# Memory key/value projection for cross-attention reworked to a token-major layout with wide weight blocks

A Trainium2 kernel in Tile, reviewed for correctness before it was run.

## The reference

~~~python
import math
import jax, jax.numpy as jnp
from jax import lax
import numpy as np
D_MODEL = 1024
BATCH = 1
SEQ = 512
DEPTH = 2
N_EVEN = (DEPTH + 1) // 2
N_ODD = DEPTH // 2
MEM_LEN = 256
NORM_EPS = 1e-6
MLA_HEADS = 8
MLA_NOPE = 64
MLA_ROPE = 32
MLA_QK = MLA_NOPE + MLA_ROPE
MLA_V = 64
MLA_Q_RANK = 384
MLA_KV_RANK = 256
ROPE_BASE = 10000.0
Q_BLOCK = 128
RW_HEADS = 8
RW_HEAD = 64
RW_DIM = RW_HEADS * RW_HEAD
RW_DECAY_LORA = 64
RW_AAA_LORA = 64
RW_GATE_LORA = 128
RW_LN_EPS = 64e-5
MLA_IN = MLA_Q_RANK + MLA_KV_RANK + MLA_ROPE
RW_IN = 3 * RW_DIM + RW_DECAY_LORA + RW_AAA_LORA + RW_GATE_LORA
EVEN_IN = MLA_IN + RW_IN
EVEN_MIX = MLA_HEADS * MLA_V + RW_DIM
SSM_INNER = 2 * D_MODEL
SSM_HEAD = 64
SSM_HEADS = SSM_INNER // SSM_HEAD
SSM_GROUPS = 4
SSM_STATE = 128
SSM_CONV = 4
SSM_CHUNK = 256
SSM_CONV_DIM = SSM_INNER + 2 * SSM_GROUPS * SSM_STATE
ODD_IN = SSM_INNER + SSM_CONV_DIM + SSM_HEADS
X_HEADS = 4
X_HEAD = 128
X_DIM = X_HEADS * X_HEAD
FFN_HIDDEN = -((-8 * D_MODEL) // (3 * 256)) * 256
kernel_name = "hybrid_mla_rwkv7_mamba2_memxattn"
def rms_norm(x, g, eps=NORM_EPS):
    xf = x.astype(jnp.float32)
    y = xf * lax.rsqrt(jnp.mean(xf * xf, axis=-1, keepdims=True) + eps)
    return (y * g.astype(jnp.float32)).astype(x.dtype)
def apply_rope(x, positions):
    half = x.shape[-1] // 2
    inv_freq = ROPE_BASE ** (-jnp.arange(half, dtype=jnp.float32) / half)
    ang = positions.astype(jnp.float32)[:, :, None, None] * inv_freq
    cos, sin = jnp.cos(ang), jnp.sin(ang)
    xf = x.astype(jnp.float32)
    x1, x2 = xf[..., :half], xf[..., half:]
    return jnp.concatenate([x1 * cos - x2 * sin, x2 * cos + x1 * sin], axis=-1).astype(x.dtype)
def causal_block_attention(q, k, v):
    b, s, h, dk = q.shape
    nb = s // Q_BLOCK
    scale = dk ** -0.5
    qb = jnp.moveaxis(q.reshape(b, nb, Q_BLOCK, h, dk), 1, 0)
    k_idx = jnp.arange(s)
    def block(args):
        q_blk, blk = args
        scores = jnp.einsum("bqhd,bkhd->bhqk", q_blk, k, preferred_element_type=jnp.float32) * scale
        q_idx = blk * Q_BLOCK + jnp.arange(Q_BLOCK)
        scores = jnp.where(k_idx[None, :] <= q_idx[:, None], scores, -jnp.inf)
        probs = jax.nn.softmax(scores, axis=-1).astype(v.dtype)
        return jnp.einsum("bhqk,bkhd->bqhd", probs, v)
    out = lax.map(block, (qb, jnp.arange(nb)))
    return jnp.moveaxis(out, 0, 1).reshape(b, s, h, v.shape[-1])
def mla_group(p, positions, q_norm, w_uq, kv_norm, w_ukv, q_hnorm, k_hnorm):
    b, s, _ = p.shape
    c_q = rms_norm(p[..., :MLA_Q_RANK], q_norm)
    c_kv = rms_norm(p[..., MLA_Q_RANK:MLA_Q_RANK + MLA_KV_RANK], kv_norm)
    k_rope = p[..., MLA_Q_RANK + MLA_KV_RANK:]
    q = (c_q @ w_uq).reshape(b, s, MLA_HEADS, MLA_QK)
    kv = (c_kv @ w_ukv).reshape(b, s, MLA_HEADS, MLA_NOPE + MLA_V)
    k_nope, v = kv[..., :MLA_NOPE], kv[..., MLA_NOPE:]
    k = jnp.concatenate([k_nope, jnp.broadcast_to(k_rope[:, :, None, :], (b, s, MLA_HEADS, MLA_ROPE))], axis=-1)
    q = rms_norm(q, q_hnorm)
    k = rms_norm(k, k_hnorm)
    q = jnp.concatenate([q[..., :MLA_NOPE], apply_rope(q[..., MLA_NOPE:], positions)], axis=-1)
    k = jnp.concatenate([k[..., :MLA_NOPE], apply_rope(k[..., MLA_NOPE:], positions)], axis=-1)
    return causal_block_attention(q, k, v).reshape(b, s, MLA_HEADS * MLA_V)
def token_shift(p, mu):
    prev = jnp.pad(p, ((0, 0), (1, 0), (0, 0)))[:, :-1]
    return p + (prev - p) * mu
def wkv7_scan(r, w, k, v, a, bb):
    b, s, h, n = r.shape
    xs = tuple(jnp.moveaxis(t.astype(jnp.float32), 1, 0) for t in (r, w, k, v, a, bb))
    def step(state, inp):
        r_t, w_t, k_t, v_t, a_t, b_t = inp
        sa = jnp.einsum("bhvk,bhk->bhv", state, a_t)
        state = state * w_t[:, :, None, :] + sa[..., None] * b_t[:, :, None, :] + v_t[..., None] * k_t[:, :, None, :]
        return state, jnp.einsum("bhvk,bhk->bhv", state, r_t)
    state0 = jnp.zeros((b, h, n, n), jnp.float32)
    _, ys = lax.scan(step, state0, xs)
    return jnp.moveaxis(ys, 0, 1)
def rwkv7_group(p, mu, w0, w2, a0, a2, g2, k_k, k_a, r_k, ln_g, ln_b):
    b, s, _ = p.shape
    p = token_shift(p, mu)
    r = p[..., :RW_DIM]
    k = p[..., RW_DIM:2 * RW_DIM]
    v = p[..., 2 * RW_DIM:3 * RW_DIM]
    o = 3 * RW_DIM
    xw = p[..., o:o + RW_DECAY_LORA]
    o += RW_DECAY_LORA
    xa = p[..., o:o + RW_AAA_LORA]
    o += RW_AAA_LORA
    xg = p[..., o:o + RW_GATE_LORA]
    w_log = -jax.nn.softplus(-(w0 + jnp.tanh(xw) @ w2)) - 0.5
    decay = jnp.exp(-jnp.exp(w_log.astype(jnp.float32)))
    a = jax.nn.sigmoid(a0 + xa @ a2)
    g = jax.nn.sigmoid(xg) @ g2
    heads = lambda t: t.reshape(b, s, RW_HEADS, RW_HEAD)
    kk = heads(k * k_k).astype(jnp.float32)
    kk = kk / jnp.maximum(jnp.sqrt(jnp.sum(kk * kk, axis=-1, keepdims=True)), 1e-12)
    k = k * (1.0 + (a - 1.0) * k_a)
    r_h, k_h, v_h, a_h = heads(r), heads(k), heads(v), heads(a).astype(jnp.float32)
    y = wkv7_scan(r_h, heads(decay), k_h, v_h, -kk, kk * a_h)
    mean = jnp.mean(y, axis=-1, keepdims=True)
    var = jnp.mean(jnp.square(y - mean), axis=-1, keepdims=True)
    y = ((y - mean) * lax.rsqrt(var + RW_LN_EPS)).reshape(b, s, RW_DIM)
    y = (y * ln_g.astype(jnp.float32) + ln_b.astype(jnp.float32)).astype(p.dtype)
    bonus = jnp.sum(r_h * k_h * r_k, axis=-1, keepdims=True) * v_h
    y = y + bonus.reshape(b, s, RW_DIM)
    return y * g
def even_mixer(h, positions, norm, w_in, q_norm, w_uq, kv_norm, w_ukv, q_hnorm, k_hnorm,
               mu, w0, w2, a0, a2, g2, k_k, k_a, r_k, ln_g, ln_b, w_out):
    proj = rms_norm(h, norm) @ w_in
    y_mla = mla_group(proj[..., :MLA_IN], positions, q_norm, w_uq, kv_norm, w_ukv, q_hnorm, k_hnorm)
    y_rw = rwkv7_group(proj[..., MLA_IN:], mu, w0, w2, a0, a2, g2, k_k, k_a, r_k, ln_g, ln_b)
    return jnp.concatenate([y_mla, y_rw], axis=-1) @ w_out
def causal_depthwise_conv(x, w, bias):
    width, c = w.shape
    out = lax.conv_general_dilated(x, w[:, None, :].astype(x.dtype), window_strides=(1,),
                                   padding=((width - 1, 0),),
                                   dimension_numbers=("NWC", "WIO", "NWC"),
                                   feature_group_count=c)
    return out + bias
def ssd_chunked(x, a, b_in, c_in):
    bsz, s, n_heads, head_p = x.shape
    n_groups, n_state = b_in.shape[2], b_in.shape[3]
    e_per = n_heads // n_groups
    L = SSM_CHUNK
    nc = -(-s // L)
    pad = nc * L - s
    padt = lambda t: jnp.pad(t.astype(jnp.float32), ((0, 0), (0, pad)) + ((0, 0),) * (t.ndim - 2))
    xc = padt(x).reshape(bsz, nc, L, n_groups, e_per, head_p)
    ac = padt(a).reshape(bsz, nc, L, n_groups, e_per)
    bc = padt(b_in).reshape(bsz, nc, L, n_groups, n_state)
    cc = padt(c_in).reshape(bsz, nc, L, n_groups, n_state)
    xs = tuple(jnp.moveaxis(t, 1, 0) for t in (xc, ac, bc, cc))
    causal = jnp.tril(jnp.ones((L, L), dtype=bool))[None, :, :, None, None]
    def step(state, inp):
        x_c, a_c, b_c, c_c = inp
        cum = jnp.cumsum(a_c, axis=1)
        seg = cum[:, :, None] - cum[:, None, :]
        decay = jnp.exp(jnp.where(causal, seg, -jnp.inf))
        cb = jnp.einsum("blgn,bsgn->blsg", c_c, b_c)
        y = jnp.einsum("blsg,blsge,bsgep->blgep", cb, decay, x_c)
        y = y + jnp.einsum("blgn,bgepn->blgep", c_c, state) * jnp.exp(cum)[..., None]
        to_end = jnp.exp(cum[:, -1:] - cum)
        state = state * jnp.exp(cum[:, -1])[..., None, None] + jnp.einsum("blgn,blge,blgep->bgepn", b_c, to_end, x_c)
        return state, y
    state0 = jnp.zeros((bsz, n_groups, e_per, head_p, n_state), jnp.float32)
    _, ys = lax.scan(step, state0, xs)
    return jnp.moveaxis(ys, 0, 1).reshape(bsz, nc * L, n_heads, head_p)[:, :s]
def mamba2_mixer(h, norm, w_in, conv_w, conv_b, dt_bias, a_log, d_skip, gnorm, w_out):
    b, s, _ = h.shape
    proj = rms_norm(h, norm) @ w_in
    z = proj[..., :SSM_INNER]
    xbc = proj[..., SSM_INNER:SSM_INNER + SSM_CONV_DIM]
    dt_raw = proj[..., SSM_INNER + SSM_CONV_DIM:]
    xbc = jax.nn.silu(causal_depthwise_conv(xbc, conv_w, conv_b))
    gn = SSM_GROUPS * SSM_STATE
    xs = xbc[..., :SSM_INNER].reshape(b, s, SSM_HEADS, SSM_HEAD)
    b_in = xbc[..., SSM_INNER:SSM_INNER + gn].reshape(b, s, SSM_GROUPS, SSM_STATE)
    c_in = xbc[..., SSM_INNER + gn:].reshape(b, s, SSM_GROUPS, SSM_STATE)
    dt = jax.nn.softplus(dt_raw.astype(jnp.float32) + dt_bias.astype(jnp.float32))
    A = -jnp.exp(a_log.astype(jnp.float32))
    xf = xs.astype(jnp.float32)
    y = ssd_chunked(xf * dt[..., None], dt * A, b_in, c_in)
    y = y + xf * d_skip.astype(jnp.float32)[:, None]
    y = y.reshape(b, s, SSM_INNER) * jax.nn.silu(z.astype(jnp.float32))
    y = y.reshape(b, s, SSM_GROUPS, SSM_INNER // SSM_GROUPS)
    y = y * lax.rsqrt(jnp.mean(y * y, axis=-1, keepdims=True) + NORM_EPS)
    y = (y.reshape(b, s, SSM_INNER) * gnorm.astype(jnp.float32)).astype(h.dtype)
    return y @ w_out
def memory_cross_attention(h, mem, norm_x, norm_mem, wq, wkv, q_hnorm, k_hnorm, wo):
    b, s, _ = h.shape
    m = mem.shape[1]
    q = (rms_norm(h, norm_x) @ wq).reshape(b, s, X_HEADS, X_HEAD)
    kv = (rms_norm(mem, norm_mem) @ wkv).reshape(b, m, 2, X_HEADS, X_HEAD)
    q = rms_norm(q, q_hnorm)
    k = rms_norm(kv[:, :, 0], k_hnorm)
    v = kv[:, :, 1]
    scores = jnp.einsum("bqhd,bmhd->bhqm", q, k, preferred_element_type=jnp.float32) * (X_HEAD ** -0.5)
    probs = jax.nn.softmax(scores, axis=-1).astype(v.dtype)
    out = jnp.einsum("bhqm,bmhd->bqhd", probs, v).reshape(b, s, X_DIM)
    return out @ wo
def swiglu_ffn(h, norm, w13, w2):
    u = rms_norm(h, norm) @ w13
    return (jax.nn.silu(u[..., :FFN_HIDDEN]) * u[..., FFN_HIDDEN:]) @ w2
def setup_inputs(seed: int = 0) -> dict:
    key = jax.random.key(seed)
    ks = iter(jax.random.split(key, 64))
    f32 = jnp.float32
    def nrm(shape, fan_in, scale=1.0):
        return scale * fan_in ** -0.5 * jax.random.normal(next(ks), shape, f32)
    def gain(shape):
        return 1.0 + 0.05 * jax.random.normal(next(ks), shape, f32)
    def unif(shape, lo, hi):
        return jax.random.uniform(next(ks), shape, f32, lo, hi)
    E, O, L = N_EVEN, N_ODD, DEPTH
    x = jax.random.normal(next(ks), (BATCH, SEQ, D_MODEL), f32)
    mem = jax.random.normal(next(ks), (BATCH, MEM_LEN, D_MODEL), f32)
    positions = (jax.random.randint(next(ks), (BATCH, 1), 0, 1024, jnp.int32)
                 + jnp.arange(SEQ, dtype=jnp.int32)[None, :])
    dt0 = jnp.exp(unif((O, SSM_HEADS), math.log(1e-3), math.log(1e-1)))
    return {
        "x": x, "mem": mem, "positions": positions,
        "ev_norm": gain((E, D_MODEL)),
        "ev_w_in": nrm((E, D_MODEL, EVEN_IN), D_MODEL),
        "mla_q_norm": gain((E, MLA_Q_RANK)),
        "mla_w_uq": nrm((E, MLA_Q_RANK, MLA_HEADS * MLA_QK), MLA_Q_RANK),
        "mla_kv_norm": gain((E, MLA_KV_RANK)),
        "mla_w_ukv": nrm((E, MLA_KV_RANK, MLA_HEADS * (MLA_NOPE + MLA_V)), MLA_KV_RANK),
        "mla_q_hnorm": gain((E, MLA_QK)),
        "mla_k_hnorm": gain((E, MLA_QK)),
        "rw_mu": unif((E, RW_IN), 0.0, 1.0),
        "rw_w0": unif((E, RW_DIM), -6.0, -1.0),
        "rw_w2": nrm((E, RW_DECAY_LORA, RW_DIM), RW_DECAY_LORA),
        "rw_a0": 0.1 * jax.random.normal(next(ks), (E, RW_DIM), f32),
        "rw_a2": nrm((E, RW_AAA_LORA, RW_DIM), RW_AAA_LORA),
        "rw_g2": nrm((E, RW_GATE_LORA, RW_DIM), RW_GATE_LORA),
        "rw_k_k": unif((E, RW_DIM), 0.7, 1.0),
        "rw_k_a": unif((E, RW_DIM), 0.8, 1.2),
        "rw_r_k": 0.1 * jax.random.normal(next(ks), (E, RW_HEADS, RW_HEAD), f32),
        "rw_ln_g": gain((E, RW_DIM)),
        "rw_ln_b": 0.02 * jax.random.normal(next(ks), (E, RW_DIM), f32),
        "ev_w_out": nrm((E, EVEN_MIX, D_MODEL), EVEN_MIX),
        "od_norm": gain((O, D_MODEL)),
        "od_w_in": nrm((O, D_MODEL, ODD_IN), D_MODEL),
        "ssm_conv_w": nrm((O, SSM_CONV, SSM_CONV_DIM), SSM_CONV),
        "ssm_conv_b": 0.02 * jax.random.normal(next(ks), (O, SSM_CONV_DIM), f32),
        "ssm_dt_bias": dt0 + jnp.log(-jnp.expm1(-dt0)),
        "ssm_a_log": jnp.log(unif((O, SSM_HEADS), 1.0, 16.0)),
        "ssm_d": gain((O, SSM_HEADS)),
        "ssm_gnorm": gain((O, SSM_INNER)),
        "od_w_out": nrm((O, SSM_INNER, D_MODEL), SSM_INNER),
        "xa_norm_x": gain((L, D_MODEL)),
        "xa_norm_mem": gain((L, D_MODEL)),
        "xa_wq": nrm((L, D_MODEL, X_DIM), D_MODEL),
        "xa_wkv": nrm((L, D_MODEL, 2 * X_DIM), D_MODEL),
        "xa_q_hnorm": gain((L, X_HEAD)),
        "xa_k_hnorm": gain((L, X_HEAD)),
        "xa_wo": nrm((L, X_DIM, D_MODEL), X_DIM),
        "ffn_norm": gain((L, D_MODEL)),
        "ffn_w13": nrm((L, D_MODEL, 2 * FFN_HIDDEN), D_MODEL),
        "ffn_w2": nrm((L, FFN_HIDDEN, D_MODEL), FFN_HIDDEN),
    }
def reference(x, mem, positions,
              ev_norm, ev_w_in, mla_q_norm, mla_w_uq, mla_kv_norm, mla_w_ukv, mla_q_hnorm, mla_k_hnorm,
              rw_mu, rw_w0, rw_w2, rw_a0, rw_a2, rw_g2, rw_k_k, rw_k_a, rw_r_k, rw_ln_g, rw_ln_b, ev_w_out,
              od_norm, od_w_in, ssm_conv_w, ssm_conv_b, ssm_dt_bias, ssm_a_log, ssm_d, ssm_gnorm, od_w_out,
              xa_norm_x, xa_norm_mem, xa_wq, xa_wkv, xa_q_hnorm, xa_k_hnorm, xa_wo,
              ffn_norm, ffn_w13, ffn_w2):
    h = x
    for i in range(DEPTH):
        j = i // 2
        if i % 2 == 0:
            h = h + even_mixer(h, positions, ev_norm[j], ev_w_in[j], mla_q_norm[j], mla_w_uq[j],
                               mla_kv_norm[j], mla_w_ukv[j], mla_q_hnorm[j], mla_k_hnorm[j],
                               rw_mu[j], rw_w0[j], rw_w2[j], rw_a0[j], rw_a2[j], rw_g2[j],
                               rw_k_k[j], rw_k_a[j], rw_r_k[j], rw_ln_g[j], rw_ln_b[j], ev_w_out[j])
        else:
            h = h + mamba2_mixer(h, od_norm[j], od_w_in[j], ssm_conv_w[j], ssm_conv_b[j],
                                 ssm_dt_bias[j], ssm_a_log[j], ssm_d[j], ssm_gnorm[j], od_w_out[j])
        h = h + memory_cross_attention(h, mem, xa_norm_x[i], xa_norm_mem[i], xa_wq[i], xa_wkv[i],
                                       xa_q_hnorm[i], xa_k_hnorm[i], xa_wo[i])
        h = h + swiglu_ffn(h, ffn_norm[i], ffn_w13[i], ffn_w2[i])
    return h
_drawn_inputs = setup_inputs
def setup_inputs(seed=0):
    import zlib
    import numpy as np
    out = dict(_drawn_inputs(seed))
    spreads = {}
    factors = {'mla_q_norm': 7.735,
     'mla_kv_norm': 5.64,
     'mla_q_hnorm': 7.714,
     'mla_k_hnorm': 8.0,
     'rw_a0': 3.062,
     'rw_ln_b': 5.002,
     'ssm_conv_b': 3.199,
     'xa_norm_x': 7.151,
     'xa_norm_mem': 5.08,
     'xa_q_hnorm': 7.177,
     'xa_k_hnorm': 7.711}
    for name, (base, spread) in spreads.items():
        noise = np.random.default_rng([zlib.crc32(name.encode()), seed]).standard_normal(out[name].shape)
        drawn = base * np.exp(spread * noise) if base else spread * noise
        out[name] = __import__('jax').numpy.asarray(drawn.astype(out[name].dtype))
    for name, factor in factors.items():
        out[name] = (out[name] * factor).astype(out[name].dtype)
    return out
~~~

## The kernel before

This version passed the check below.

Parts that the change does not touch are left out, as marked.

~~~python
import math
from contextlib import ExitStack, contextmanager
import numpy as np
import concourse.bass as bass
import concourse.tile as tile
from concourse import mybir
from concourse._compat import with_exitstack
F32 = mybir.dt.float32
F32R = mybir.dt.float32r
BF16 = mybir.dt.bfloat16
I32 = mybir.dt.int32
AF = mybir.ActivationFunctionType
ALU = mybir.AluOpType
AX = mybir.AxisListType
PSUM = bass.MemoryType.PSUM
DRAM = bass.MemoryType.DRAM
P = 128
T = 512
D = 1024
KD = D // P
EPS = 1e-6
NT = T // P
MEM = 256
NEG = -1.0e30
KAPPA = math.exp(-0.5)
LNS = "natural_log_exp_and_others"
# ... lines 27 to 58 left out
_CONST, _COFF = _const_table()
_ROWS = [
# ... lines 61 to 67 left out
def kernel_body(ctx: ExitStack, tc: tile.TileContext, a: dict, out: bass.AP, stage: str = "exfoXF"):
    nc = tc.nc
    V, S, G, TE = nc.vector, nc.scalar, nc.gpsimd, nc.tensor
    def pool(name, bufs=1, space=None, side=None):
        kw = {} if space is None else {"space": space}
        kw["reuse_waits"] = "tile"
        return tc.tile_pool(name=name, bufs=bufs, side=side, **kw)
# ... lines 75 to 90 left out
    def ps(tag="ps", n="", w=512):
        p_, tags = next(c for c in reversed(cur) if tag in c[1])
        return p_.tile([P, w], F32, tag=tag, name=nm(n or tag), bufs=tags[tag])
# ... lines 94 to 96 left out
    switch = []
    def act(o, i, f, scale=1.0, bias=0.0, **kw):
        ins = S.activation(o, i, f, scale=scale, bias=bias, **kw)
        if f in (AF.Silu, AF.Tanh, AF.Sin):
# ... lines 101 to 108 left out
    def tt(e, o, x, y, op):
        return e.tensor_tensor(o, x, y, op=op)
    def stt(o, x, sc, y, op0, op1):
        return V.scalar_tensor_tensor(o, x, sc, y, op0=op0, op1=op1)
    ctab = cp.tile([P, _CONST.shape[1]], F32, name="ctab")
# ... lines 114 to 121 left out
    ones = cp.tile([P, P], F32, name="ones")
    V.memset(ones, 1.0)
    def ccol(v, name):
        t = cp.tile([P, 1], F32, name=name)
# ... lines 126 to 130 left out
    hpi_c = ccol(math.pi / 2, "hpi_c")
    def wload(src, r0, kt, c0, n):
        return wload3(src[r0:r0 + kt * P, c0:c0 + n].rearrange("(k p) n -> p k n", p=P), kt, n)
    def wraw(src, kt, n, raw=None):
        if raw is None:
            raw = wp.tile([P, 1024], F32, tag="wraw", name=nm("wraw"), bufs=2)
# ... lines 137 to 140 left out
    SQA, DVA, PX = (3, 3, 3)
    HOLDK = 3
# ... lines 143 to 152 left out
    def wload3(src, kt, n, raw=None):
        raw = wraw(src, kt, n) if raw is None else raw
        def parts():
            hi = wp.tile([P, 1024], F32R, tag="whi", name=nm("whi"))
            lo = wp.tile([P, 1024], F32R, tag="wlo", name=nm("wlo"))
# ... lines 158 to 164 left out
        return parts
    def kblock(src, c0, kk):
        return src[kk * 256:(kk + 1) * 256, c0:c0 + 512].rearrange("(k p) n -> p k n", p=P), 2, 512
    hT = [pers.tile([P, T], F32, name=f"hT{i}") for i in range(KD)]
    FIRST = 672 + 10 * P
# ... lines 170 to 172 left out
    colt = cp.tile([P, ngrp * P], F32, name="colt")
    evc = cp.tile([P, 8], F32, name="evc")
    odpar = cp.tile([P, 2], F32, name="odpar")
    dcol = cp.tile([P, 16], F32, name="dcol")
# ... lines 177 to 230 left out
    def wload4(src, kt, n):
        raw = wp.tile([P, 1024], F32, tag="wraw", name=nm("wraw"), bufs=2)
# ... lines 233 to 235 left out
        hi = wp.tile([P, 1024], F32R, tag="whi", name=nm("whi"))
        lo = wp.tile([P, 1024], F32R, tag="wlo", name=nm("wlo"))
# ... lines 238 to 241 left out
    def split(hi, lo, src, g=None):
        if g is None:
            return act(hi, src, AF.Copy), tt(V, lo, src, hi, ALU.subtract)
        return act(hi, src, AF.Copy, scale=g), stt(lo, src, g, hi, ALU.mult, ALU.subtract)
    def mm3(o, w, wl, x, xl, first, last):
        mm(o, w, x, first, False)
        mm(o, w, xl, False, False)
        mm(o, wl, x, False, last)
    def mm3t(o, x, xl, w, wl, first, last):
        mm(o, x, w, first, False)
        mm(o, x, wl, False, False)
        mm(o, xl, w, False, last)
    def rsqn(xp, o, src, scale, eps, tag, bufs=1):
        v = xp.tile(list(o.shape), F32, tag=tag + "v", name=nm("nv"), bufs=bufs)
        t = xp.tile(list(o.shape), F32, tag=tag + "t", name=nm("nt"), bufs=bufs)
        V.tensor_scalar(v, src, scale, eps, op0=ALU.mult, op1=ALU.add)
        act(t, v, AF.Ln)
        act(o, t, AF.Exp, scale=-0.5)
        tt(V, t, o, o, ALU.mult)
        stt(t, t, -0.5, v, ALU.mult, ALU.mult)
        stt(o, t, 1.5, o, ALU.add, ALU.mult)
    def rsq(o, src, scale, bias):
        act(o, src, AF.Ln, scale=scale, bias=bias)
        act(o, o, AF.Exp, scale=-0.5)
    def transpose_in(dst, src_tiles, k):
        n = len(src_tiles)
        pt = ps("ps", "trans_pt1")
        for j, s_ in enumerate(src_tiles):
            TE.transpose(pt[:, j * P:(j + 1) * P], s_[:, k * P:(k + 1) * P], ident)
        act(dst, pt[:, :n * P], AF.Copy)
    def prenorm(xp, gains, tmp=("ss", "sq", 2), tag="ps", before=lambda k: None):
        xh, xl = [], []
        R = xp.tile([P, T], F32, tag="R", name=nm("R"))
        tss, tsq, bufs = tmp
        ss = xp.tile([P, T], F32, tag=tss, name=nm("ss"))
        first = gains is evc
        def squares(k):
# ... lines 279 to 281 left out
            sq = xp.tile([P, T], F32, tag=tsq, name=nm("sq"), bufs=bufs)
            if k < (4 if first else SQA):
                tt(G, sq, hT[k], hT[k], ALU.mult)
            else:
                act(sq, hT[k], AF.Square)
            summed[:] = [tt(G if k < (6 if first else DVA) else V, ss, ss, sq, ALU.add)]
        for k in range(KD):
            before(k)
            h_ = xp.tile([P, T], F32R, tag=f"xh{k}", name=nm("xh"))
            l_ = xp.tile([P, T], F32R, tag=f"xl{k}", name=nm("xl"))
# ... lines 292 to 296 left out
            if first or k < DVA:
                squares(k)
        for k in range(DVA, 0 if first else KD):
            squares(k)
        def fin():
            if switch:
                logs()
            pr = ps(tag, "preno_pr1")
            mm(pr, ones, ss, True, True)
            rsq(R, pr, 1.0 / D, eps_c)
        return xh, xl, R, fin
    class Dense:
        def __init__(self):
            self.jobs = []
            self.gen = None
            self.left = 0
        def add(self, load, n, run):
            self.jobs.append([load, n, run, None])
            self.left += n
        def _load(self, i, parts):
            if i < len(self.jobs):
                job = self.jobs[i]
                if job[3] is None:
# ... lines 320 to 322 left out
        def piece(self):
            if self.gen is None:
# ... lines 325 to 328 left out
                self._load(2, False)
                load, n, run, w = self.jobs.pop(0)
                self.gen, self.n = run(*w), n
            next(self.gen)
            self.n -= 1
# ... lines 334 to 347 left out
        def flush(self):
            while self.piece():
                pass
    def lin_job(xh, xl, sink, tag="lin", n=T, m=P):
        def run(w, wl):
            o = ps(tag, "lin")
            kt = len(xh)
            for k in range(kt):
                mm3(o[:m, :n], w[:, k, :], wl[:, k, :], xh[k], xl[k], k == 0, k == kt - 1)
                if k == kt - 1:
                    sink(o)
                yield
        return run
    def kouter(dq, src, c0, xh, xl, sinks, tags=("lin",) * 4, raws=(), last=lambda: None):
        def run(w, wl, kk, po):
            if kk == 0:
                po.extend(ps(t, "lin") for t in tags)
            for k in range(2):
                kg = kk * 2 + k
                if kg == KD - 1:
                    last()
                for i in range(4):
                    js = slice(i * P, (i + 1) * P)
                    mm3(po[i], w[:, k, js], wl[:, k, js], xh[kg], xl[kg], kg == 0, kg == KD - 1)
                    if kg == KD - 1:
                        sinks[i](po[i])
                    yield
        po = []
        for kk in range(4):
            dq.add(lambda kk=kk: wload3(*kblock(src, c0, kk), *raws[kk:kk + 1]), 8,
                   lambda w, wl, kk=kk: run(w, wl, kk, po))
    def add_h(i, src):
        tt(V, hT[i], hT[i], src, ALU.add)
# ... lines 381 to 387 left out
    def weave(main, side, *fills, lag=0.0, lead=0):
# ... lines 389 to 394 left out
        for q, n, b, *part_ in fills:
            n = q.left if n is None else n
            f0, f1 = part_ or (0.0, 1.0)
            ev += [(f0 + (f1 - f0) * (k // b * b + 0.5 * b) / n, 2, q) for k in range(n)]
        ev.sort(key=lambda e: (e[0], e[1]))
        hist = [last_mm[0]] * (lead + 1)
        for _, pr_, g in ev:
# ... lines 402 to 408 left out
    memT = []
    def mem_norm(tag):
        kvp = ctx.enter_context(pool("memkvp"))
        memT.extend(kvp.tile([P, MEM], F32, name=f"memT{i}") for i in range(KD))
        with pool("memn") as mp:
            nsum = mp.tile([P, 2], F32, name="nsum")
            mts = []
            for j in range(2):
                mt = mp.tile([P, D], F32, name=f"mem{j}")
                nc.sync.dma_start(mt, a["mem"][0, j * P:(j + 1) * P, :])
                junk = mp.tile([P, D], F32, tag="junk", name=nm("junk"))
                act(junk, mt, AF.Square, accum_out=nsum[:, j:j + 1])
                mts.append(mt)
            rsq(nsum, nsum, 1.0 / D, eps_c)
            for j in range(2):
                act(mts[j], mts[j], AF.Copy, scale=nsum[:, j:j + 1])
            for k in range(KD):
                pt = ps(tag, "mem_t")
                for j in range(2):
                    TE.transpose(pt[:, j * P:(j + 1) * P], mts[j][:, k * P:(k + 1) * P], ident)
                V.tensor_copy(memT[k], pt[:, :MEM])
    def mem_kv(layer, dq, aux, side=None, tags=("lin",)):
        es = ExitStack()
        mp = es.enter_context(pool(f"memkv{layer}", side=side))
        t_ = lambda tag, bufs=2: mp.tile([P, MEM], F32, tag=tag, name=nm(tag), bufs=bufs)
        mh, ml = [], []
        for k in range(KD):
            h_ = mp.tile([P, MEM], F32R, name=nm("mh"))
            l_ = mp.tile([P, MEM], F32R, name=nm("ml"))
            split(h_, l_, memT[k], col("xa_norm_mem", layer * 8 + k))
            mh.append(h_)
            ml.append(l_)
        k2 = mp.tile([P, 4, MEM], F32, name=nm("k2"))
        vh = mp.tile([P, 2, 512], F32R, name=nm("vh"))
        vl = mp.tile([P, 2, 512], F32R, name=nm("vl"))
        gk = mp.tile([P, 1], F32, name=nm("gk"))
        stt(gk, col("xa_q_hnorm", layer), 128.0 ** -0.5, col("xa_k_hnorm", layer), ALU.mult, ALU.mult)
        def key(h):
            def sink(o):
                kf, sq, rk = t_("kf"), t_("ksq", 1), t_("rk", 1)
                act(kf, o[:, :MEM], AF.Copy)
                act(sq, kf, AF.Square)
                pr = ps(aux, "mem_k_pr1")
                mm(pr[:, :MEM], ones, sq, True, True)
                rsqn(mp, rk, pr[:, :MEM], 1.0 / 128, EPS, "rk")
                stt(k2[:, h, :], kf, gk, rk, ALU.mult, ALU.mult)
            return sink
        def value(h):
            def sink(o):
                vf = t_("kf")
                act(vf, o[:, :MEM], AF.Copy)
                pt = ps(aux, "mem_v")
                for j in range(2):
                    TE.transpose(pt[:, j * P:(j + 1) * P], vf[:, j * P:(j + 1) * P], ident)
                ptv = pt[:, :MEM].rearrange("p (j d) -> p j d", d=P)
                hs = slice(h * P, (h + 1) * P)
                act(vh[:, :, hs], ptv, AF.Copy)
                tt(V, vl[:, :, hs], ptv, vh[:, :, hs], ALU.subtract)
            return sink
        for sink, c in ((key, 0), (value, 512)):
            for h in range(4):
                dq.add(lambda c=c, h=h: wload(a["xa_wkv"][layer], 0, KD, c + h * P, P), KD,
                       lin_job(mh, ml, sink(h), tags[h % len(tags)], MEM))
        return es, k2, vh, vl
    def cross(layer, mem):
        es, k2, vh, vl = mem
        dq = Dense()
        with es, pool(f"xa{layer}") as xp, psum(lin=3, sc=2, pt=2, po=1):
            xh, xl, R, fin = prenorm(xp, colr("xa_norm_x", 8, layer * 8), tag="sc")
            rq = xp.tile([P, 16], F32, tag="rq", name=nm("rq"))
            q, oh, ol = {}, {}, {}
            def queries(hp):
                def run(w, wl, kk, pq):
                    if kk == 0:
                        pq.extend(ps("lin", "xattn_q") for _ in range(2))
                    elif hp == 0:
                        fin()
                    for k in range(4):
                        kg = kk * 4 + k
                        for j in range(2):
                            js = slice(j * P, (j + 1) * P)
                            mm3(pq[j], w[:, k, js], wl[:, k, js], xh[kg], xl[kg], kg == 0, kg == KD - 1)
                            if kg == KD - 1:
                                qh = xp.tile([P, T], F32, tag=f"q{hp * 2 + j}", name=nm("q"))
                                tt(V, qh, pq[j], R, ALU.mult)
                                q[hp * 2 + j] = qh
                            yield
                pq = []
                for kk in range(2):
                    dq.add(lambda kk=kk: wload(a["xa_wq"][layer], kk * 4 * P, 4, hp * 256, 256), 8,
                           lambda w, wl, kk=kk: run(w, wl, kk, pq))
            def norms(hp):
                pss = ps("sc", "xattn_pss1")
                for j in range(2):
                    sq = xp.tile([P, T], F32, tag="qsq", name=nm("qsq"), bufs=2)
                    act(sq, q[hp * 2 + j], AF.Square)
                    for i in range(NT):
                        c = j * NT + i
                        mm(pss[:, c:c + 1], sq[:, i * P:(i + 1) * P], ones[:, 0:1], True, True)
                rsqn(xp, rq[:, hp * 8:hp * 8 + 8], pss[:, :8], 1.0 / 128, EPS, f"rq{hp}")
            def attend(h):
                pr_ = xp.tile([P, NT, MEM], F32, tag="prob", name=nm("prob"), bufs=2)
                mx = xp.tile([P, NT], F32, tag="mx", name=nm("mx"), bufs=2)
                sm = xp.tile([P, NT], F32, tag="sm", name=nm("sm"), bufs=2)
                nb = xp.tile([P, NT], F32, tag="nb", name=nm("nb"), bufs=2)
                for qp in range(2):
                    sc = ps("sc", "xattn_sc2")
                    for j in range(2):
                        i = qp * 2 + j
                        mm(sc[:, j * MEM:(j + 1) * MEM], q[h][:, i * P:(i + 1) * P], k2[:, h, :], True, True)
                    if qp == 0 and h % 2 == 0:
                        norms(h // 2)
                    scv = sc.rearrange("p (j m) -> p j m", j=2)
                    jj = slice(qp * 2, qp * 2 + 2)
                    V.tensor_reduce(mx[:, jj], scv, AX.X, ALU.max)
                    stt(nb[:, jj], mx[:, jj], -1.0, rq[:, h * NT + qp * 2:h * NT + qp * 2 + 2], ALU.mult, ALU.mult)
                    for j in range(2):
                        i = qp * 2 + j
                        act(pr_[:, i, :], scv[:, j, :], AF.Exp, scale=rq[:, h * NT + i:h * NT + i + 1],
                            bias=nb[:, i:i + 1], accum_out=sm[:, i:i + 1])
                    V.reciprocal(sm[:, jj], sm[:, jj])
                    tt(V, pr_[:, jj, :], pr_[:, jj, :], sm[:, jj].unsqueeze(2).to_broadcast([P, 2, MEM]), ALU.mult)
                    yield
                po = ps("po", "xattn_po3")
                for mt in range(2):
                    pt = ps("pt", "xattn_pt4")
                    for i in range(NT):
                        TE.transpose(pt[:, i * P:(i + 1) * P], pr_[:, i, mt * P:(mt + 1) * P], ident)
                    pth = xp.tile([P, T], F32R, tag="pth", name=nm("pth"), bufs=2)
                    ptl = xp.tile([P, T], F32R, tag="ptl", name=nm("ptl"), bufs=2)
                    split(pth, ptl, pt)
                    yield
                    hs = slice(h * P, (h + 1) * P)
                    mm3(po, vh[:, mt, hs], vl[:, mt, hs], pth, ptl, mt == 0, mt == 1)
                h_ = xp.tile([P, T], F32R, tag=f"oh{h}", name=nm("oh"))
                l_ = xp.tile([P, T], F32R, tag=f"ol{h}", name=nm("ol"))
                split(h_, l_, po)
                oh[h], ol[h] = h_, l_
                yield
            def out_pair(hp):
                for i4 in range(2):
                    def run(w, wl, i4=i4):
                        for j in range(4):
                            js = slice(j * P, (j + 1) * P)
                            o = ps("lin", "lin")
                            for k in range(2):
                                h = hp * 2 + k
                                mm3(o, w[:, k, js], wl[:, k, js], oh[h], ol[h], k == 0, k == 1)
                                if k:
                                    add_h(i4 * 4 + j, o)
                                yield
                    dq.add(lambda i4=i4: wload(a["xa_wo"][layer], hp * 256, 2, i4 * 512, 512), 8, run)
            def steps(n, *hs):
                return [(part(g, n), (1,) * n) for g in hs]
            queries(0)
            dq.flush()
# ... lines 565 to 572 left out
    HID = 2816
    def ffn(layer, done=None):
        w13 = a["ffn_w13"][layer].rearrange("k (s n) -> k s n", s=2)
        w2 = a["ffn_w2"][layer]
        with pool(f"ffn{layer}") as xp, psum(lin=8):
            xh, xl, R, fin = prenorm(xp, colr("ffn_norm", 8, layer * 8), tag="lin")
            t0 = 0
            for n in (6, 6, 6, 4):
                gh, gl = [], []
                for i in range(0, n, 2):
                    c = (t0 + i) * P
                    us = [ps("lin") for _ in range(4)]
                    for kk in range(KD // 2):
                        if t0 + i == 0 and kk == 3:
                            fin()
                        w, wl = wload4(w13[kk * 256:(kk + 1) * 256, :, c:c + 256], 2, 256)
                        for k in range(2):
                            kg = kk * 2 + k
                            for u in range(4):
                                s, j = u % 2, u // 2
                                js = slice(j * P, (j + 1) * P)
                                mm3(us[u], w[:, k, s, js], wl[:, k, s, js], xh[kg], xl[kg], kg == 0, kg == KD - 1)
                    for j in range(2):
                        s1 = xp.tile([P, T], F32, tag="s1", name=nm("s1"), bufs=2)
                        s2 = xp.tile([P, T], F32, tag="s2", name=nm("s2"), bufs=2)
# ... lines 598 to 601 left out
                        h_ = xp.tile([P, T], F32R, tag=f"gh{i + j}", name=nm("gh"), bufs=2)
                        l_ = xp.tile([P, T], F32R, tag=f"gl{i + j}", name=nm("gl"), bufs=2)
                        split(h_, l_, s1)
                        gh.append(h_)
                        gl.append(l_)
                if done is not None and n == 4:
                    for o2 in range(4):
                        w, wl = wload(w2, t0 * P, 4, o2 * 256, 256)()
                        for j in range(2):
                            o = ps("lin")
                            js = slice(j * P, (j + 1) * P)
                            for k in range(4):
                                mm3(o, w[:, k, js], wl[:, k, js], gh[k], gl[k], k == 0, k == 3)
                            add_h(o2 * 2 + j, o)
                        done(o2, xp)
                    break
                for o4 in range(2):
                    os_ = [ps("lin") for _ in range(4)]
                    for kk in range(n // 2):
                        w, wl = wload(w2, (t0 + kk * 2) * P, 2, o4 * 512, 512)()
                        for k in range(2):
                            kg = kk * 2 + k
                            for j in range(4):
                                js = slice(j * P, (j + 1) * P)
                                mm3(os_[j], w[:, k, js], wl[:, k, js], gh[kg], gl[kg], kg == 0, kg == n - 1)
                    for j in range(4):
                        add_h(o4 * 4 + j, os_[j])
                t0 += n
    B0, B1, B2 = 2, 3, 1
    NAX = 0.8
    DF = (0.05, 1)
    AF_ = (0.05, 0.95)
    Z0, Z1 = 16, 10
    SW, SF, LG = (16, 7, 0.3)
    LE, LX, LO = 6, 6, 4
    def even_mixer():
        win = a["ev_w_in"][0]
        wout = a["ev_w_out"][0].rearrange("(a j p) n -> j p a n", a=2, p=P)
        C0 = 672
        nothing = (iter(()), ())
        dq, aq = Dense(), Dense()
        rwx = ExitStack()
        with pool("rwkv", side="right") as rp, pool("mlac", side="right") as cp_, pool("rwdram", space=DRAM) as dp:
            rt = rwx.enter_context(pool("rwtmp"))
            bg = [rp.tile([P, 8, 2, 64], F32, tag="uBG", name=nm("uBG"), bufs=2) for _ in range(2)]
            gv = [rp.tile([P, 2, 8, 64], F32, tag="ugv", name=nm("ugv"), bufs=2) for _ in range(2)]
            lent = [rt.tile([P, 8, 2, 64], F32, tag=n, name=nm(n), bufs=b) for n, b in
                    (("ar", 2), ("ar", 2), ("uRB", 1))]
            lent = [t.rearrange("p a b c -> p (a b c)") for t in bg + lent]
            xin = [t.rearrange("p (t n) -> p t n", n=256) for t in lent[:4]]
            rows = lent[4][:, :ngrp * P].rearrange("p (g n) -> p g n", n=P)
            loads = load_inputs(xin, rows, [t.rearrange("p a b c -> p (a b c)") for t in gv])
            next(loads)
            rw = rwkv_tiles(rp, rt)
            ml = mla_tiles(cp_)
            mixx = ExitStack()
            xp = mixx.enter_context(pool("mixx", side="right"))
            spill = dp.tile([12 * P, T], F32, name="spill")
            with psum(lin=4, ps=2):
                turn_gains(rows)
                xh, xl, R, fin = prenorm(xp, evc, ("css", "sst", 1), before=lambda k: turn_input(xin, k))
                def proj(c0, sink, m=P):
                    dq.add(lambda: wload(win, 0, KD, c0, m), KD, lin_job(xh, xl, sink, m=m))
                def shift(i, get):
                    def sink(o):
                        pd = xp.tile([P, T + 1], F32, tag="pd", name=nm("pd"), bufs=2)
                        G.memset(pd[:, 0:1], 0.0)
                        tt(V, pd[:, 1:T + 1], o, R, ALU.mult)
                        s_, done = get()
                        act(s_, pd[:, 1:T + 1], AF.Copy, scale=rw["one_mu"][:, i:i + 1])
                        stt(s_, pd[:, 0:T], col("rw_mu", i), s_, ALU.mult, ALU.add)
                        done()
                    return sink
                def shifted(i, get):
                    proj(C0 + i * P, shift(i, get))
                def half_tanh(x):
                    act(x, x, AF.Tanh, scale=0.5)
                    V.tensor_scalar(x, x, 0.5, 0.5, op0=ALU.mult, op1=ALU.add)
                def spilled(i):
                    def get():
                        s_ = xp.tile([P, T], F32, tag="sst", name=nm("sst"))
                        return s_, lambda: nc.sync.dma_start(spill[i * P:(i + 1) * P, :], s_)
                    return get
                def loaded(hp):
                    hd = {}
                    for i, n in enumerate("rkv"):
                        hd[n] = rt.tile([P, T], F32, tag=n + "s", name=nm(n + "s"), bufs=2 if n == "v" else 1)
# ... lines 689 to 702 left out
                with tc.issue_after(switch[-1].ins), tc.issue_after(summed[0].ins):
# ... lines 704 to 706 left out
                    dall = xp.tile([P, 16, 2], F32, name="dall")
# ... lines 708 to 711 left out
                hd0 = {n: rt.tile([P, T], F32, tag=n + "s", name=nm(n + "s"), bufs=2 if n == "v" else 1) for n in "rkv"}
# ... lines 713 to 723 left out
            with psum(fb=1, ug=2), psum(ux=1):
# ... lines 725 to 729 left out
                with pool("mla", side="right") as mp, psum(lin=1, mt=1, ms=1, mo=1):
                    mla_mid(mp, ml)
                    yt = {}
                    def put(i):
                        tag = f"{i // 4}"
                        h_ = mp.tile([P, T], F32R, tag="yh" + tag, name=nm("yh"), bufs=1)
                        l_ = mp.tile([P, T], F32R, tag="yl" + tag, name=nm("yl"), bufs=1)
                        yt[i] = (h_, l_)
                        return lambda src: split(h_, l_, src)
                    def wout_pair(j, tags=("lin",)):
                        for i4 in range(2):
                            def run(w, wl, i4=i4):
                                for jj in range(4):
                                    js = slice(jj * P, (jj + 1) * P)
                                    yy = [yt[j], yt[4 + j]]
                                    o = ps(tags[jj % len(tags)], "lin")
                                    for k in range(2):
                                        mm3(o, w[:, k, js], wl[:, k, js], yy[k][0], yy[k][1], k == 0, k == 1)
                                        if k:
                                            add_h(i4 * 4 + jj, o)
                                        yield
                            dq.add(lambda i4=i4: wload3(wout[j][:, :, i4 * 512:(i4 + 1) * 512], 2, 512), 8, run)
                    at = [mla_pair(mp, ml, j, dq, aq, put) for j in range(4)]
                    at[0][0]()
                    weave((w0, NW[SW:]), (f1, NF[SF:]), (dq, None, 1), lead=LE)
                    for hp in range(1, 5):
# ... lines 756 to 764 left out
                        else:
                            rwx.close()
                            mem_norm("ug")
                            mem = mem_kv(0, dq, "ug", tags=("lin", "ug"))
                            side.append(iter((None,)))
                            n.append(Z1)
                        main = (within(hp, fs[hp]), NW) if hp < 4 else nothing
                        weave(main, (chain(*side), n), (dq, None if hp < 4 else dq.left - Z0, B1, *DF), (aq, None, B2, *AF_), lead=LE)
                    wout_pair(3, ("lin", "ms", "ug", "mt"))
                    dq.flush()
        return mem
    def rwkv_tiles(rp, rt):
        rw = {n: (rp if n in ("g2", "xg") else rt).tile([P, w], dt, name=n) for n, w, dt in (
# ... lines 778 to 780 left out
    def rwkv_setup(rw):
# ... lines 782 to 789 left out
        nc.sync.dma_start(rw["g2"], a["rw_g2"][0])
        stt(rw["cent"], bones, -1.0 / 64, ident, ALU.mult, ALU.add)
    def rwkv_steps(rp, rt, rw, loaded):
        NC = T // 64
# ... lines 794 to 796 left out
        def t_(tag, bufs=1, shape=(P, T)):
            p_ = rp if tag in ("fa", "fb", "EL", "bv") else rt
            return p_.tile(list(shape), F32, tag=tag, name=nm(tag), bufs=bufs)
        v3 = lambda x: x.rearrange("p (c l) -> p c l", l=64)
        fl = lambda x: x.rearrange("p c l -> p (c l)")
        bc = lambda x: x.unsqueeze(1).to_broadcast([P, NC, 32])
        def u_(tag, shape, bufs=1):
            p_ = rp if tag in ("M", "N", "R2", "U0", "BG", "gv", "S") else rt
            return p_.tile([P] + list(shape), F32, tag="u" + tag, name=nm(tag), bufs=bufs)
# ... lines 806 to 809 left out
        def sigmoid(o, x, negb):
            act(o, x, AF.Exp, scale=-1.0, bias=negb)
            act(o, o, AF.Ln, bias=1.0)
            act(o, o, AF.Exp, scale=-1.0)
        def front(hp, f):
# ... lines 815 to 834 left out
            E = t_("E", 1, (P, NC, 65))
# ... lines 836 to 839 left out
            EL = t_("EL", 2, (P, NC))
# ... lines 841 to 875 left out
        NF = (3, 3, 2, 3.5, 2, 2.5, 2.5)
        def blocks_of_8(AT, X):
            U = u_("Tm", (8, 32))
            small = u_("W", (NC, 64))
            B, XB, TB = (small[:, i, :].rearrange("p (t s) -> p t s", t=8) for i in range(3))
# ... lines 881 to 895 left out
        def within(hp, f):
            ar, EL = f["ar"], f["EL"]
            RB, BG = u_("RB", (NC, 2, 64)).rearrange("p c a b -> p c (a b)"), u_("BG", (NC, 2, 64), 2)
# ... lines 899 to 930 left out
            AT = u_("AT", (NC, 32))
            stt(AT, gba[:, :, 32:64], rowm[:, 1:2], gba[:, :, 0:32], ALU.mult, ALU.add)
            X = u_("X", (NC, 32), 2)
            XT = u_("XT", (NC, 32), 2)
# ... lines 935 to 950 left out
            for m in range(2):
                LT = u_("LT", (NC, 32))
# ... lines 953 to 969 left out
                X, XT = Xn, XTn
                between[2 * m + 1]()
                yield
            XF = u_("XF", (NC, 64))
# ... lines 974 to 1026 left out
        NW = (1.5, 1.5, 4, 2, 3, 3, 3, 3, 3, 2, 1.7, 1.7, 1.7, 1.7, 1.6, 1.6)
        def across(hp, f, put):
            M, N, R2, U0, BG, gkb, vT = (f[n] for n in ("M", "N", "R2", "U0", "BG", "gkb", "vT"))
            S_ = u_("S", (NC - 2, 64))
# ... lines 1031 to 1063 left out
        NA = (1.6,) * 6 + (3, 4)
        return front, within, across, NF, NW, NA
    def mla_tiles(cp_):
        t_ = lambda tag, shape, dt=F32: cp_.tile(list(shape), dt, name=nm(tag))
# ... lines 1068 to 1077 left out
    def mla_setup(ml, tp, rt):
        MAGIC = 12582912.0
# ... lines 1080 to 1084 left out
        b_ = lambda tag, shape, dt=F32: tp.tile(list(shape), dt, name=nm(tag))
        w_ = lambda tag, dt=F32: rt.tile([P, T], dt, tag=tag, name=nm("rope"), bufs=1)
# ... lines 1087 to 1132 left out
    def mla_low(ml, proj, xp, R):
# ... lines 1134 to 1140 left out
        for j, n, gname in ((0, 3, "mla_q_norm"), (1, 2, "mla_kv_norm")):
            for i in range(n):
                def sink_(o, i=i, j=j, n=n, gname=gname):
                    if i == 0:
                        sums()
                    c = xp.tile([P, T + 1], F32, tag="pd", name=nm("pd"), bufs=2)[:, 0:T]
                    tt(V, c, o, R, ALU.mult)
                    split(ml[f"h{j}"][i], ml[f"l{j}"][i], c, col(gname, i))
                    if i == 0:
                        acc["ss"] = xp.tile([P, T], F32, tag="css", name=nm("css"))
                        act(acc["ss"], c, AF.Square)
                    else:
                        sq = xp.tile([P, T], F32, tag="sst", name=nm("csq"))
# ... lines 1154 to 1158 left out
        def sink_r(o):
            sums()
            c = xp.tile([P, T + 1], F32, tag="pd", name=nm("pd"), bufs=2)[0:32, 0:T]
# ... lines 1162 to 1167 left out
    def mla_mid(mp, ml):
# ... lines 1169 to 1172 left out
        k0, tmp = krot[:, :, 0:32], mp.tile([P, NT, 32], F32, name=nm("rtmp"))
# ... lines 1174 to 1182 left out
    def mla_pair(mp, ml, j, dq, aq, put):
        t_ = lambda tag, shape, bufs=1, dt=F32: mp.tile(list(shape), dt, tag=tag, name=nm(tag), bufs=bufs)
        D_ = {}
        rr = ml["rr"]
        def load_q():
            raw = wp.tile([P, 1024], F32, tag="wraw", name=nm("wraw"), bufs=2)
# ... lines 1189 to 1191 left out
            def parts():
                hi = wp.tile([P, 1024], F32R, tag="whi", name=nm("whi"))[:, :768].rearrange("p (x n) -> p x n", n=P)
                lo = wp.tile([P, 1024], F32R, tag="wlo", name=nm("wlo"))[:, :768].rearrange("p (x n) -> p x n", n=P)
# ... lines 1195 to 1200 left out
            return parts
        def run_q(w, wl):
            D_["qT"] = []
            D_["n"] = t_("nq", (P, 2, NT, 2))
            for h in range(2):
# ... lines 1206 to 1219 left out
                yield
        def run_k(w, wl):
            kt, v = t_("ktok", (P, NT, 2, P)), t_("vtok", (P, NT, 2, 64), 2)
            D_["v"] = v
# ... lines 1224 to 1258 left out
        def run_a():
# ... lines 1260 to 1275 left out
            def turn(i, h):
# ... lines 1277 to 1283 left out
                prs[i, h] = pT
            def value(i):
                for kt in range(i + 1):
                    for h in range(2):
# ... lines 1288 to 1307 left out
    def odd_mixer():
# ... lines 1309 to 1311 left out
        INNER = 2048
        NC = T // P
        HG = 8
        dq = Dense()
        OSP, OMK = (11, 0)
        ODUR = (2, ) + (2.5, ) * 4 + (3, ) * 8 + (1, 3, 3)
        xpool = ExitStack()
        xp = xpool.enter_context(pool("odx", side="right"))
        with pool("odd") as op, pool("oddram", space=DRAM) as dp, \
                psum(lin=3, pc=2, py=2, ps2=1):
            xh, xl, R, fin = prenorm(xp, colr("od_norm", 8), tag="py")
            t_ = lambda tag, shape, bufs=1, dt=F32: op.tile(list(shape), dt, tag=tag, name=nm(tag), bufs=bufs)
            def proj(c0, sink, m=P):
                dq.add(lambda: wload(win, 0, KD, c0, m), KD, lin_job(xh, xl, sink, m=m))
            q = slice(96, 128)
            par = odpar
            act(par[q, 1:2], par[q, 1:2], AF.Exp)
            cdram = dp.tile([32, T], F32, name="cdram")
            edram = dp.tile([32, NC], F32, name="edram")
            xdram = dp.tile([32, T], F32, name="xdram")
            tms = t_("tms", (P, 3, NC, 32))
            smask = cst("smask")
            def steps(o):
                i_ = lambda tag: op.tile([P, T], F32, tag=tag, name=nm(tag))
# ... lines 1336 to 1368 left out
            def conv(ci, dst):
                def sink(o):
                    pd = t_("pd", (P, T + 3), 2)
                    G.memset(pd[:, 0:3], 0.0)
# ... lines 1373 to 1391 left out
            def gates(g):
                zs = [t_(f"z{i}", (P, T)) for i in range(4)]
                for i in range(4):
                    def sink(o, z=zs[i]):
                        stt(z, o, 0.5, R, ALU.mult, ALU.mult)
                        silu(z)
                    proj((g * 4 + i) * P, sink)
                return zs
            def out(g, yh, yl):
                for i2 in range(KD // 2):
                    def run(w, wl, i2=i2):
                        for j in range(2):
                            js = slice(j * P, (j + 1) * P)
# ... lines 1405 to 1411 left out
            def core(g, d, zs, res):
                Bt, Ct, xf = d["B"], d["C"], d["xf"]
                EL = t_("EL", (P, HG, NC), 2)
# ... lines 1415 to 1426 left out
                BT = t_("BT", (P, NC, P))
# ... lines 1428 to 1431 left out
                CB = t_("CB", (P, NC, P))
# ... lines 1433 to 1543 left out
    else:
        with pool("start") as sp_, psum(ps=2):
            xin = [sp_.tile([P, NT, 256], F32, name=nm("xin")) for _ in range(4)]
            rows = sp_.tile([P, ngrp, P], F32, name="rows")
# ... lines 1548 to 1571 left out
    def emit(o2, op):
        for i in range(NT):
# ... lines 1574 to 1576 left out
            ot = op.tile([P, 256], F32, tag="ot", name=nm("ot"), bufs=4)
# ... lines 1578 to 1585 left out
_INS = [
# ... lines 1587 to 1594 left out
def kernel(**inputs):
# ... lines 1596 to 1599 left out
    for name in _INS:
        v = np.ascontiguousarray(inputs[name])
        arrays[f"in_{name}_dram"] = v
        aps[name] = nc.dram_tensor(f"in_{name}_dram", v.shape, mybir.dt.from_np(v.dtype), kind="ExternalInput").ap()
    arrays["in_consts_dram"] = _CONST
    aps["consts"] = nc.dram_tensor("in_consts_dram", _CONST.shape, F32, kind="ExternalInput").ap()
    out = nc.dram_tensor("out_0_dram", (1, T, D), F32, kind="ExternalOutput").ap()
# ... lines 1607 to 1611 left out
~~~

## The change

The memory tokens become the stationary operand and 512-column blocks of `xa_wkv` stream past them, so each half of the projection is two PSUM banks accumulated over four weight blocks. Values then land directly in the `[token, head*d]` layout that cross-attention reads, with no transposes. Keys are normalised per token and head with a free-axis reduction, then transposed four heads per bank and scaled by the combined gain on the way out. Key transposes are queued between value blocks so that the key normalisation is hidden, and the number of pieces held back (`Z0`) is re-tuned for the smaller piece count.

~~~diff
--- before.py
+++ after.py
@@ -429,9 +429,8 @@
                 V.tensor_copy(memT[k], pt[:, :MEM])
     def mem_kv(layer, dq, aux, side=None, tags=("lin",)):
         es = ExitStack()
         mp = es.enter_context(pool(f"memkv{layer}", side=side))
-        t_ = lambda tag, bufs=2: mp.tile([P, MEM], F32, tag=tag, name=nm(tag), bufs=bufs)
         mh, ml = [], []
         for k in range(KD):
             h_ = mp.tile([P, MEM], F32R, name=nm("mh"))
             l_ = mp.tile([P, MEM], F32R, name=nm("ml"))
@@ -442,34 +441,49 @@
         vh = mp.tile([P, 2, 512], F32R, name=nm("vh"))
         vl = mp.tile([P, 2, 512], F32R, name=nm("vl"))
         gk = mp.tile([P, 1], F32, name=nm("gk"))
         stt(gk, col("xa_q_hnorm", layer), 128.0 ** -0.5, col("xa_k_hnorm", layer), ALU.mult, ALU.mult)
-        def key(h):
-            def sink(o):
-                kf, sq, rk = t_("kf"), t_("ksq", 1), t_("rk", 1)
-                act(kf, o[:, :MEM], AF.Copy)
-                act(sq, kf, AF.Square)
-                pr = ps(aux, "mem_k_pr1")
-                mm(pr[:, :MEM], ones, sq, True, True)
-                rsqn(mp, rk, pr[:, :MEM], 1.0 / 128, EPS, "rk")
-                stt(k2[:, h, :], kf, gk, rk, ALU.mult, ALU.mult)
-            return sink
-        def value(h):
-            def sink(o):
-                vf = t_("kf")
-                act(vf, o[:, :MEM], AF.Copy)
-                pt = ps(aux, "mem_v")
-                for j in range(2):
-                    TE.transpose(pt[:, j * P:(j + 1) * P], vf[:, j * P:(j + 1) * P], ident)
-                ptv = pt[:, :MEM].rearrange("p (j d) -> p j d", d=P)
-                hs = slice(h * P, (h + 1) * P)
-                act(vh[:, :, hs], ptv, AF.Copy)
-                tt(V, vl[:, :, hs], ptv, vh[:, :, hs], ALU.subtract)
-            return sink
-        for sink, c in ((key, 0), (value, 512)):
-            for h in range(4):
-                dq.add(lambda c=c, h=h: wload(a["xa_wkv"][layer], 0, KD, c + h * P, P), KD,
-                       lin_job(mh, ml, sink(h), tags[h % len(tags)], MEM))
+        def project(c0, done):
+            po = []
+            def run(w, wl, kk):
+                if kk == 0:
+                    po.extend(ps(tags[j % len(tags)], "mem_kv") for j in range(2))
+                for k in range(2):
+                    kg = kk * 2 + k
+                    for j in range(2):
+                        js = slice(j * P, (j + 1) * P)
+                        mm3t(po[j], mh[kg][:, js], ml[kg][:, js], w[:, k, :], wl[:, k, :], kg == 0, kg == KD - 1)
+                        if kg == KD - 1:
+                            done(j, po[j])
+                        yield
+            return [lambda kk=kk: dq.add(lambda: wload3(*kblock(a["xa_wkv"][layer], c0, kk)), 4,
+                                         lambda w, wl: run(w, wl, kk)) for kk in range(4)]
+        kn = [mp.tile([P, 4, P], F32, name=nm("kn")) for _ in range(2)]
+        def key(j, o):
+            ov = o.rearrange("p (h d) -> p h d", h=4)
+            sq = mp.tile([P, 4, P], F32, tag="ksq", name=nm("ksq"), bufs=1)
+            n, r = (mp.tile([P, 4], F32, tag=t, name=nm(t), bufs=2) for t in ("kss", "rk"))
+            act(sq, ov, AF.Square)
+            act(kn[j], ov, AF.Copy)
+            V.tensor_reduce(n, sq, AX.X, ALU.add)
+            rsqn(mp, r, n, 1.0 / 128, EPS, "rk", 2)
+            tt(V, kn[j], kn[j], r.unsqueeze(2).to_broadcast([P, 4, P]), ALU.mult)
+        def turn_keys():
+            for j in range(2):
+                pt = ps(aux, "mem_kT")
+                for h in range(4):
+                    TE.transpose(pt[:, h * P:(h + 1) * P], kn[j][:, h, :], ident)
+                act(k2[:, :, j * P:(j + 1) * P], pt.rearrange("p (h m) -> p h m", h=4), AF.Copy, scale=gk)
+                yield
+        def value(j, o):
+            act(vh[:, j, :], o, AF.Copy)
+            tt(V, vl[:, j, :], o, vh[:, j, :], ALU.subtract)
+        keys, values = project(0, key), project(512, value)
+        for q in keys + values[:2]:
+            q()
+        dq.add(lambda: (), 2, turn_keys)
+        for q in values[2:]:
+            q()
         return es, k2, vh, vl
     def cross(layer, mem):
         es, k2, vh, vl = mem
         dq = Dense()
@@ -630,9 +644,9 @@
     B0, B1, B2 = 2, 3, 1
     NAX = 0.8
     DF = (0.05, 1)
     AF_ = (0.05, 0.95)
-    Z0, Z1 = 16, 10
+    Z0, Z1 = 9, 10
     SW, SF, LG = (16, 7, 0.3)
     LE, LX, LO = 6, 6, 4
     def even_mixer():
         win = a["ev_w_in"][0]
~~~

## The check

The check is the build for the chip, then a run in the instruction-level simulator with its race detector on. The run must end, and the outputs must be finite and agree with the reference within bounds. The ways it can end:

A. it passes
B. a data race: two accesses to the same memory (SBUF, PSUM or DRAM) that nothing orders, a PSUM bank conflict among them
C. a semaphore race: a wait that different increments can meet, or an increment or clear that is not ordered with a wait and can change what the wait sees
D. deadlock or hang: instructions wait on each other for ever, whether the build finds the cycle, the simulator stops, or the run times out
E. NaN or inf turns up in an output or on the way
F. wrong values: finite, but they differ from the reference by more than the check allows
G. a read of memory that was never written or still holds another tile's data, or an access out of bounds
H. the build refuses the kernel: no space, an operand or instruction that the hardware rules do not allow, or a check of the builder such as low-precision accumulation
I. the chip stops the program with an error

## The review, before the run

**PSUM slots, the most exposed part.** `po.extend(ps(tags[j % len(tags)], "mem_kv") for j in range(2))` opens two full banks and holds them over four jobs (16 pieces). The old code held one bank for 8 pieces.

In the even mixer the tags are `("lin", "ug")` with `lin=1, ug=2`. Keys hold `lin` and one `ug`. Values reuse `lin` after both ScalarE reads in `key(0, ...)`, which need nothing from the value matmuls.

`turn_keys` runs after `values[:2]`, while the value bank `po[1]` still holds one `ug`. Its two `pt` tiles must pass one after the other through the second `ug` slot. The first is released by its `act(k2[...])`, so the second can follow. This needs slots to come from a free pool, not by strict rotation, and Tile allocates that way. At `hp == 4` the main stream is `nothing`, so `within` is not competing. The hidden part of `across` could still use `ug`, but the old code also held one `ug` through a job and took another in its sink.

In the odd mixer the call is not shown. With the default `("lin",)` and `lin=3`, two banks are held and one is free, and jobs in `dq` run in sequence.

**Accumulation.** Each `[P, 512]` F32 output is exactly one 2 KiB bank, so the two open groups never clear each other's written bits. `kg == 0` and `kg == KD - 1` open and close each group once over 4 × 2 values of `kg`. Four transposes into one bank already occur in `attend`.

**Queue counts.** `run` yields 2 × 2 = 4 times and is added with 4. `turn_keys` yields twice and is added with 2. The total is 34 pieces instead of 64. `Z0 = 9` leaves one `turn_keys` piece and the last two value jobs. `dq.flush()` finishes them inside the same PSUM scope, before `return mem`.

`lambda: ()` supplies no operands, and `turn_keys` takes none. `_load` tests `is None`, so an empty tuple counts as loaded. Converted `(hi, lo)` tuples must already survive a second `_load`, and `run_a()` is an existing job body with no arguments.

**Closures.** `lambda kk=kk:` binds the block index, and the inner lambdas capture that parameter. `po`, `c0` and `done` belong to each `project` call.

**Layout.** `mm3t(po[j], mh[kg][:, js], ...)` gives tokens of half `j` on partitions and 512 columns free. Columns 0–511 are keys and 512–1023 are values, as in the reference reshape. `vh[:, j, :]` is the same `[token, j, h*128+d]` that `cross` slices as `vh[:, mt, hs]`. Transposing `kn[j][:, h, :]` gives `[d, token]`, which lands in `k2[:, h, j*P:(j+1)*P]`. `gk` is per `d`, hence per partition, so `scale=gk` is right.

**Numerics.** The sum of squares is over the innermost 128 columns of each head, in fp32, followed by the same `rsqn` with its Newton step. The three-product split drops only lo×lo, as before.

**Ordering.** `kn[j]` goes from ScalarE write to VectorE in-place multiply to TensorE read, tracked by tile. In `value`, the VectorE read of `o` follows the ScalarE read because it needs `vh`. `ksq` has one buffer, and its second write waits for the first reduction. All of `k2`, `vh` and `vl` is written over `j` = 0, 1.

**SBUF.** The old temporaries were 6 KiB per partition (`kf` 2, `ksq`, `rk`, `rkv`, `rkt`). The new ones are `kn` 4 KiB plus `ksq` 2 KiB, also 6 KiB, plus eight `[P, 4]` slots. That is a few hundred bytes more in a pool of about 34 KiB. A refusal would need the earlier version to have fitted almost exactly.

**Operands.** The moving operand is 512 wide and the stationary one 128×128, both F32R. Weight blocks fill the 1024-column `wraw` exactly, as in `kouter`.

Least trusted: the `ug` or auxiliary slot taken in `turn_keys` while the value banks are open, especially at the unseen odd-mixer call.

A 81%, B 1%, C 1%, D 6%, E 1%, F 3%, G 1%, H 5%, I 1%.

Forecast: A.

## The result

The version passed the check. It also gave the right result on a Trainium2 chip.

## Which parts matter

Each of these was run through the same check:

- the change without its part at lines 433 to 433 (from `t_ = lambda tag, bufs=2: mp.tile([P, MEM], F32, tag=tag, name=nm(tag),`) of the kernel before: passed the check
- the change without its part at lines 634 to 634 (from `Z0, Z1 = 16, 10`) of the kernel before: passed the check

## Why

**What was run.** The full change passed the check and gave the right result on the chip. With the deletion of `t_` undone it passed too, as expected, since nothing in the new body calls `t_`. With `Z0` back at 16 it also passed. So `Z0 = 9` is scheduling and not a condition for correctness. No run isolates the places below; for those the argument is by reading.

**PSUM slots in the even mixer.** This is the tightest place in the lines shown. The tags are `("lin", "ug")` with `lin=1` and `ug=2`.
- In code order the key group takes `lin` and one `ug`, the value group takes the same two tags, then `turn_keys` takes `ug` twice, then the last two value blocks run.
- The value group can take `lin` once the two reads in `key(0, ...)`, `act(sq, ov, AF.Square)` and `act(kn[j], ov, AF.Copy)`, are done. Neither needs a value matmul.
- During `turn_keys` the value group holds one `ug`. The first transposed bank takes the other, and `act(k2[:, :, j * P:(j + 1) * P], ...)` frees it for the second. Slots come from a free pool, so the second need not wait for the value bank.
- The margin is one slot: with `ug=1`, the transposes would wait for a bank whose last matmuls come after them in code order, and the build would depend on those matmuls being scheduled ahead of the transposes (not run).

**Two accumulation groups open at once.** Each `po[j]` is 512 fp32 columns, exactly one bank. The Trainium skill's page "PSUM — Partial Sum Buffer" says a starting matmul clears written bits over its whole bank, on the quadrants it writes. Here the two groups never share one. `kg` runs 0 to 7 over four blocks of two, so `kg == 0` opens and `kg == KD - 1` closes each group once. Both 128-token halves at 512 columns would not fit in one bank; narrower groups interleaved in one bank, each with its own starting matmul, would lose partial sums (not run).

**Queue counts and closures.** `run` yields 2 × 2 = 4 times and is added with 4. `turn_keys` yields twice and is added with 2. The total is 16 + 8 + 2 + 8 = 34 pieces, and `dq.flush()` drains the remainder before `return mem`. The default in `lambda kk=kk: dq.add(...)` is essential: the lambdas are called after the list is built. Without it every block would carry `kk = 3`, `po` would stay empty and `po[j]` would raise an index error at build (not run).

**Order of key work.** `turn_keys` is queued after all four key blocks, so in program order `kn[j]` is written before it is transposed. Queued before the last key block, it would read a tile not yet written (not run).

**Layout.** The stationary operand is `mh[kg][:, js]`, so partitions are the tokens of half `j` and the columns are `h*128 + d`. That matches `vh[:, mt, hs]` in `cross`. `gk` holds one value per `d`. It is applied after the transpose, when `d` is on partitions, so `scale=gk` fits. Applied to `kn` before the transpose, it would have scaled tokens by gains meant for `d` (not run).

**SBUF.** Both sets of large temporaries come to 6 KiB per partition. The new version adds eight small `[P, 4]` slots.

**What is not settled.** The call for the second layer, parts of the bodies of `_load` and `piece`, and some of the other users of `ug` and `lin` at that time are in lines left out. The pass shows they fit, but not by what margin.

## On a chip

The run on the Trainium2 chip also gave the right result, so correctness there is not open for the inputs tried. The time gained or lost is open: nothing shown times either version or either value of `Z0`. How closely the simulator's F32R products match the chip's is not shown either, beyond both results being accepted.

## The review in hindsight

The forecast was right. The deciding step was the slot count for `turn_keys`: the review saw that the value group still holds one `ug`. It found that both `pt` tiles must pass through the other slot, and named the condition, "This needs slots to come from a free pool, not by strict rotation". That is the place in the shown code where the longer-held banks leave the least room, though no run shows that less room would have locked up.

It also worked out the pieces held back. With 34 pieces and `Z0 = 9`, one `turn_keys` piece and eight value pieces remain, and the flush finishes them inside the same PSUM scope. The passing run with `Z0` at 16 agrees that this number only moves work.

The layout check, from `mm3t` operands through `vh[:, mt, hs]` and `scale=gk`, closed the layout side of the wrong-values case by code. The statement about `lambda: ()` goes further than the shown lines, since `if job[3] is None:` is visible but what `_load` does with the returned value is not. The pass bears it out. No real flaw affected the result.

## What to carry to other kernels

When a projection is changed to keep several PSUM banks open across queued jobs, list the holders of each tag in code order and check that every later taker has a slot whose release does not depend on work behind it. Give accumulation groups that are open at once in the same quadrants, each with its own starting matmul, separate banks, since a starting matmul clears the written bits of the whole bank in the quadrants it writes. When operands swap roles, recheck which axis each gain or norm lies on, and count the yields of every queued generator against the number it is added with.
